# A change to a kernel

A Trainium2 kernel in raw Bass. Each change is traced through the code before it is run; then its result is given, and at the end why.

## The inputs

From the reference program:

~~~python
D_MODEL = 1024
BATCH = 1
SEQ = 512
DEPTH = 1
N_MIXERS = 2
N_ATTN_LAYERS = (DEPTH + N_MIXERS - 1) // N_MIXERS
N_FOURIER_LAYERS = DEPTH // N_MIXERS
N_DIFF_HEADS = 8
DIFF_HEAD_DIM = D_MODEL // N_DIFF_HEADS // 2
DIFF_V_DIM = 2 * DIFF_HEAD_DIM
Q_BLOCK = 128
N_FOURIER_GROUPS = 4
FOURIER_GROUP_DIM = D_MODEL // N_FOURIER_GROUPS
N_EXPERT_GROUPS = 4
EXPERTS_PER_GROUP = 4
N_EXPERTS = N_EXPERT_GROUPS * EXPERTS_PER_GROUP
EXPERT_TOP_K = 2
D_EXPERT = D_MODEL // 2
N_ADA = 6
ADA_INIT_SCALE = 0.5
EPS = 1e-6
DEPTH_2 = 2
N_ATTN_HEADS = 8
HEAD_DIM = D_MODEL // 16
ATTN_DIM = N_ATTN_HEADS * HEAD_DIM
FORGET_BIAS_MEAN = 3.0
POOL_WINDOWS = (2, 4, 8, 16)
N_POOL_GROUPS = len(POOL_WINDOWS)
POOL_GROUP_DIM = D_MODEL // 8
POOL_DIM = N_POOL_GROUPS * POOL_GROUP_DIM
EVEN_IN_DIM = 3 * ATTN_DIM + N_ATTN_HEADS + POOL_DIM
EVEN_MIX_DIM = ATTN_DIM + POOL_DIM
CONV_DIM = D_MODEL
CONV_WIDTH = 31
D_FF = 2816
FFN_CONV_WIDTH = 3
N_EVEN = (DEPTH_2 + 1) // 2
def setup_inputs(seed=0):
    out = dict(first_inputs(seed))
    for name, value in second_inputs(seed + 1).items():
        if name != "x":
            out[name + "_2"] = value
    return out
def setup_inputs(seed=0):
    import zlib
    import numpy as np
    out = dict(_drawn_inputs(seed))
    spreads = {}
    factors = {'norm_mix': 5.969,
     'norm_ffn': 4.306,
     'attn_lam_q1': 200.0,
     'attn_lam_k1': 53.16,
     'attn_lam_q2': 8.0,
     'attn_lam_k2': 8.0,
     'attn_subln': 6.316,
     'router_group_b': 8.0,
     'router_expert_b': 8.0,
     'even_q_norm_g_2': 6.118,
     'even_k_norm_g_2': 4.964,
     'odd_dw_b_2': 3.254,
     'odd_ln_b_2': 6.627,
     'ffn_conv_b_2': 3.172}
    for name, (base, spread) in spreads.items():
        noise = np.random.default_rng([zlib.crc32(name.encode()), seed]).standard_normal(out[name].shape)
        drawn = base * np.exp(spread * noise) if base else spread * noise
        out[name] = __import__('jax').numpy.asarray(drawn.astype(out[name].dtype))
    for name, factor in factors.items():
        out[name] = (out[name] * factor).astype(out[name].dtype)
    return out
~~~

## The kernel

This version passes the check below. Parts that the changes do not touch are left out, as marked.

~~~python
from contextlib import ExitStack
import concourse.bass as bass
from concourse import mybir
F32 = mybir.dt.float32
F32R = mybir.dt.float32r
I32 = mybir.dt.int32
U32 = mybir.dt.uint32
ALU = mybir.AluOpType
ACT = mybir.ActivationFunctionType
AX = mybir.AxisListType
P = 128
T = 512
NT = T // P
D = 1024
KC = D // P
H = 8
DH = 64
NE = 16
NG = 4
# ... lines 20 to 22 left out
FC = FF // P
WIN = (2, 4, 8, 16)
TAPS = 31
# ... lines 26 to 28 left out
PARTS_M = 6
AHEAD_M = 4
FIELDS = 5
# ... lines 32 to 40 left out
BIG = 1e30
# ... lines 42 to 52 left out
LAST_TAPS = TAPS - SHIFTS * LAST_SETS
# ... lines 54 to 82 left out
class Stream:
# ... lines 84 to 86 left out
        self.before = before
# ... lines 88 to 101 left out
    def split_lo(self, dve, i, c):
        s = c % SLOTS
        dve.wait_ge(self.hi_done, i * SLOTS + (c + 1))
        dve.tensor_tensor(self.lo[:, s, :], self.raw[:, s, :], self.hi[:, s, :].bitcast(F32),
                          ALU.subtract).then_inc(self.lo_done, 1)
# ... lines 107 to 113 left out
class ExpertStream:
# ... lines 115 to 124 left out
    def split_hi(self, act, base, lap, c):
        loaded, before = self.loaded[c % RING]
        act.wait_ge(loaded, lap * 16 + (before + 16 * (c // RING + 1)))
        act.wait_ge(self.used, base + (c + 1))
        act.activation(self.hi[c % PARTS_M], self.ring[:, c % RING], ACT.Copy).then_inc(self.hi_done, 1)
    def split_lo(self, dve, base, c):
        dve.wait_ge(self.hi_done, base + (c + 1))
        dve.tensor_tensor(self.lo[c % PARTS_M], self.ring[:, c % RING], self.hi[c % PARTS_M].bitcast(F32),
                          ALU.subtract).then_inc(self.lo_done, 1)
# ... lines 134 to 139 left out
def build(nc, a, out):
    ctx = ExitStack()
    with ctx:
        def sb(name, shape, dt=F32, stack=ctx):
            return stack.enter_context(nc.sbuf_tensor(name, shape, dt))
# ... lines 145 to 154 left out
        w_hi = sb("w_hi", [P, SLOTS, 1024], F32R)
        w_lo = sb("w_lo", [P, SLOTS, 1024], F32R)
# ... lines 157 to 163 stand in the diff
            pos_first = sb("pos_first", [P, P], stack=st)[:, 0:NT]
        sb("tmp_at", [P, 4, T])
# ... lines 166 to 171 left out
        at_p = tmp
        junk = sb("junk", [P, 2, P])
        std, rstd = junk[:, 0], junk[:, 1]
        w_r = sb("w_r", [P, KC, NG + NE])
        rounds = sb("rounds", [P, 1], I32)
        rounds_f = sb("rounds_f", [P, 4])
        iota_r = sb("iota_r", [P, P])
# ... lines 179 to 193 left out
        r4 = o_roots[:].rearrange("p a t h -> p (a t h)")[:, 0:12 * NT].rearrange("p (a t) -> p a t", t=NT)
# ... lines 195 to 244 left out
        with ExitStack() as st:
            with ExitStack() as st2:
                sb("h_tok_at", [P, KC * T], stack=st2)
                h_tok = sb("h_tok", [P, NT, D], stack=st2)
# ... lines 249 to 252 left out
            e_hi = sb("e_hi", [P, KC, P], F32R, stack=st)
            e_lo = sb("e_lo", [P, KC, P], F32R, stack=st)
# ... lines 255 to 263 left out
            onehot = sb("onehot", [P, 2, NT, P], F32R, stack=st)
            lg = sb("lg", [P, NT, NG + NE], stack=st)
            r44 = sb("r44", [P, 8, NT, 4], stack=st)
            r16 = sb("r16", [P, 3, NT, NE], stack=st)
            pos = sb("pos", [P, 2, NT], stack=st)
            gates = sb("gates", [P, 2, NT], stack=st)
            gate_parts = sb("gate_parts", [P, 2, 2 * NT], F32R, stack=st)
            numbers = sb("numbers", [P, 2, 2, NT], stack=st)
            slot_table = sb("slot_table", [P, NE, FIELDS], stack=st)
            slot_gate = sb("slot_gate", [P, NE], stack=st)
            slot_rows_f = sb("slot_rows_f", [P, 2, NE], stack=st)
            slot_rows = sb("slot_rows", [P, 2, NE], U32, stack=st)
            slot_late = sb("slot_late", [P, LATE * NT], stack=st)
# ... lines 277 to 283 stand in the diff
            r_tok = e_y0[:, 12 * (NG + NE):12 * (NG + NE) + NT]
            gain_diag = [(e_silu, e_hid)[k // 4][:, k % 4 * P:(k % 4 + 1) * P] for k in range(KC)]
            wr_part = e_y0[:, 0:KC * (NG + NE)].rearrange("p (k n) -> p k n", k=KC)
            wr_sum = e_y0[:, KC * (NG + NE):(KC + 1) * (NG + NE)]
        h_dram = nc.dram_tensor("h_dram", (T, D), F32, kind="Internal").ap()
        s_dram = nc.dram_tensor("s_dram", (1, D), F32, kind="Internal").ap()
# ... lines 290 to 296 stand in the diff
            return 0 if g >= CARRY else g % 2 * 2
# ... lines 298 to 301 left out
        def square_at(j):
            return tmp[:, j] if j < 4 else prod[:, j - 4]
        def sum_bank(n):
            return 2 if n == 4 else SSQ
        def head_step(g):
            return g // 8, g % 2, g % 8 // 2
        def turned_at(t):
            return (0, 2, 4, 0)[t]
# ... lines 310 to 316 left out
        def C(name, i=0, w=None):
            s = CONST[name]
            return const[:, s] if w is None else const[:, s.start + i:s.start + i + w]
# ... lines 320 to 329 left out
        in_const, in_x, in_x1, in_param, in_c = sems("in_const in_x in_x1 in_param in_c")
# ... lines 331 to 334 left out
        sm = ExpertStream(sem, a["w_m"], ring, [w_hi[:, s] for s in range(SLOTS)] + [m_hi[:, s] for s in range(PARTS_M - SLOTS)],
# ... lines 336 to 350 left out
        h_turned, h_tok_done, shift_done, h_stored, router_mm = sems("h_turned h_tok_done shift_done h_stored router_mm")
        wr_step, bias_mm, gain_diag_done, shift_in, std_split = sems("wr_step bias_mm gain_diag_done shift_in std_split")
# ... lines 353 to 358 stand in the diff
        y_evicted, scattered, y_free, y_added, y_turned = sems("y_evicted scattered y_free y_added y_turned")
        y_loaded = in_ada
        late_step, late_hi_done, late_lo_done = lam_step, std_split, route_sel
# ... lines 362 to 383 left out
        def shifted_rows(p, g, first, sets):
            n = SHIFTS * (sets - 1) + T
            rows = glu[32 * g:32 * (g + 1), p, first:first + n]
# ... lines 387 to 389 left out
        def _(sp):
# ... lines 391 to 439 left out
            n_rounds = sp.value_load(rounds[0:1, 0:1], min_val=1, max_val=NT)
# ... lines 441 to 498 left out
        def _(act):
# ... lines 500 to 533 left out
            def hi_parts(at, bias=None, after={}):
                for k in range(KC):
                    act.wait_ge(t_done, at + k + 1)
                    if bias is None:
                        ins = act.activation(h_hi[:, k], tmp[:, k % 4], ACT.Copy)
                    else:
                        ins = act.activation(h_hi[:, k], tmp[:, k % 4], ACT.Identity, bias=bias(k))
# ... lines 541 to 579 left out
            def evict_qk(c, bank):
                h, key = (c - KC) // 2, c % 2
# ... lines 582 to 647 left out
            def gain_diagonals():
                act.wait_ge(mod_done, KC + 1)
                for k in range(KC):
# ... lines 651 to 664 stand in the diff
                act.activation(h_tok[:, t].rearrange("p (b c) -> p b c", b=2), ps[:, turned_at(t):turned_at(t) + 2], ACT.Copy,
                               scale=r_tok[:, t:t + 1]).then_inc(h_tok_done, 1)
# ... lines 667 to 674 stand in the diff
                act.wait_ge(e_turned, n + 3)
                act.activation(e_hi[:].rearrange("p (b k) c -> p b (k c)", b=2), ps[:, 0:2], ACT.Copy).then_inc(e_hi_done, 1)
            def gate_silu(base, c, n):
                sm.multiplied(act, base, c)
                act.wait_ge(hid_done, n + 1)
                act.activation(e_silu[:], ps[:, 2], ACT.Silu).then_inc(silu_done, 1)
            def hidden_hi(n):
                act.wait_ge(hid_turned, n + 2)
                act.activation(hid_hi[:].rearrange("p f c -> p (f c)"), ps[:, 4], ACT.Copy).then_inc(hid_hi_done, 1)
            def evict_y(base, c, n, s):
                sm.multiplied(act, base, c)
                act.wait_ge(y_free, n + 1)
                act.activation(e_y[s][:].rearrange("p (b c) -> p b c", b=2), ps[:, 5:7], ACT.Copy).then_inc(y_evicted, 1)
# ... lines 688 to 701 left out
            with act.Fori(0, n_rounds) as r:
                base, lap = r * (12 * NE), r * NE
                for c in range(AHEAD_M):
# ... lines 705 to 713 stand in the diff
                        gate_silu(base, 3, r * NE)
                expert_tokens_hi(r * NE + 1)
# ... lines 716 to 721 left out
            act.wait_ge(y_evicted, n_rounds * NE + 1)
            for j in range(LATE):
                act.activation(late_hi[:, j], e_y[j][:], ACT.Copy).then_inc(late_hi_done, 1)
# ... lines 725 to 728 left out
            act.activation(std, rms_t[:, 0], ACT.Sqrt, bias=C("eps2"), scale=1.0 / D).then_inc(std_done, 1)
            act.activation(rms_t[:, 1], ps[:, SSQ, 0:P], ACT.Sqrt, bias=C("eps"), scale=1.0 / D).then_inc(std_done, 1)
            act.sem_inc(sq_done, KC)
            act.wait_ge(w2_in, 32)
            act.activation(wf_hi[:], w_f[:], ACT.Copy).then_inc(wf_hi_done, 1)
# ... lines 734 to 738 left out
            act.activation(negc[0:H], ps[0:H, 4], ACT.Copy).then_inc(f_copied, 1)
            sb_.multiplied(act, 0, SLOTS - 1)
            for t in range(NT):
                act.activation(v2[:, t], ps[:, t], ACT.Copy).then_inc(v2_done, 1)
# ... lines 743 to 833 left out
            def ffn_act(f, n, t_at, i0, c0):
                rms_std(n)
                sb_.split_hi(act, i0, c0 + AHEAD)
                def up(it, first):
                    for c in range(SLOTS):
# ... lines 839 to 843 left out
                        act.activation(tmp[:, c], ps[:, c], ACT.Identity,
                                       scale=PR_at("ffn_w", it, 6, 3 * p + (f * 2 + val) * 3 * FC + 2),
# ... lines 846 to 918 left out
        def _(pe):
# ... lines 920 to 1024 left out
            def values(g):
# ... lines 1026 to 1060 left out
            def turn_scaled(k, t):
                return pe.matmul(ps[:, turned_at(t) + k // 4, k % 4 * P:(k % 4 + 1) * P], x[:, k, t * P:(t + 1) * P],
                                 gain_diag[k], start=(k % 4 == 0), stop=False, skip_group_check=True)
# ... lines 1064 to 1102 left out
            for m in range(2, KC):
# ... lines 1104 to 1106 left out
                for k in range(KC):
# ... lines 1108 to 1112 left out
                    if m == 4 and k == 3:
                        pe.wait_ge(in_param, 48)
                        pe.wait_ge(wr_step, 4)
                        pe.wait_ge(gain_diag_done, KC)
# ... lines 1117 to 1126 left out
            pe.wait_ge(x_new, KC)
            logits(KC - 1)
# ... lines 1129 to 1150 stand in the diff
            pe.wait_ge(route_sel, 3)
            pe.matmul(ps[:, RB, 0:NT * NE], C("before"), r16[:, 0], start=True, stop=False, skip_group_check=True)
            for d in range(1, NT + 1):
# ... lines 1154 to 1160 stand in the diff
            def slots_of(made):
                pe.wait_ge(onehot_done, made)
                for b in range(2 * NT):
                    last = pe.matmul(ps[:, SSQ, 0:NE * FIELDS], onehot[:, b // NT, b % NT],
# ... lines 1165 to 1171 stand in the diff
                for k in range(KC):
                    last = pe.transpose(ps[:, k // 4, k % 4 * P:(k % 4 + 1) * P], e_x[s][:, k * P:(k + 1) * P], C("ident"))
# ... lines 1174 to 1189 stand in the diff
                        pe.wait_ge(e_lo_done, second_half)
                    sm.ready(pe, base, c0 + b)
                    for j in range(2):
                        hi, lo = sm.parts(c0 + b, j, FE)
                        k = 2 * b + j
                        pe.matmul(ps[:, bank], e_hi[:, k], hi, start=(k == 0), stop=False, skip_group_check=True)
                        pe.matmul(ps[:, bank], e_lo[:, k], hi, start=False, stop=False, skip_group_check=True)
                        last = pe.matmul(ps[:, bank], e_hi[:, k], lo, start=False, stop=(k == KC - 1), skip_group_check=True)
                    last.then_inc(sm.used, 1)
# ... lines 1199 to 1204 left out
            def expert_down(base, c0, n):
                pe.wait_ge(hid_lo_done, n + 2)
                pe.wait_ge(y_evicted, n + 1)
                for f in range(FEC):
# ... lines 1209 to 1215 left out
                    last.then_inc(sm.used, 1)
# ... lines 1217 to 1227 left out
            pe.sem_inc(sm.used, PARTS_M)
            pe.sem_inc(e_turned, 2)
            pe.sem_inc(hid_turned, 1)
            pe.wait_ge(rounds_done, 1)
            n_rounds = pe.value_load(rounds[0:1, 0:1], min_val=1, max_val=NT)
            with pe.Fori(0, n_rounds) as r:
                n = r * NE
                gather_first(r)
                pe.wait_ge(first_lo, r + 5)
                pe.wait_ge(silu_done, n + 1)
# ... lines 1238 to 1241 left out
                with pe.Fori(0, NE // 2 - 1) as m:
                    pe.wait_ge(e_lo_done, r * NE + m * 2 + 3)
                    expert_pe(r, m * 2 + 1, r * (NE // 2 - 1) + m, 1)
                    pe.wait_ge(e_lo_done, r * NE + m * 2 + 4)
                    expert_pe(r, m * 2 + 2, r * (NE // 2) + m + 1, 0)
                pe.wait_ge(e_lo_done, r * NE + (NE + 1))
                expert_pe(r, NE - 1, 0, 1)
# ... lines 1249 to 1255 stand in the diff
            pe.wait_ge(y_added, NT)
            for k in LAST_FIRST:
                for t in range(NT):
                    pe.matmul(ps[:, k, t * P:(t + 1) * P], y_tok[:, 0, t, k * P:(k + 1) * P], C("ident"), start=(t == 0),
# ... lines 1260 to 1573 left out
        def _(dve):
# ... lines 1575 to 1577 left out
            def normalise(h_at, gain, bias=None, after={}):
# ... lines 1579 to 1581 left out
                def lo(k):
# ... lines 1583 to 1585 left out
                    else:
                        ins = dve.scalar_tensor_tensor(out=h_lo[:, k], in0=tmp[:, k % 4], scalar=bias(k),
# ... lines 1588 to 1720 left out
            sa.split_lo(dve, 6, SLOTS - 1)
            dve.wait_ge(in_param, 48)
            dve.wait_ge(late_done, 2 * KC)
            dve.tensor_tensor(wr_part, w_r[:], mod[:, 3 * KC:4 * KC].unsqueeze(2).broadcast_to([P, KC, NG + NE]), ALU.mult)\
# ... lines 1725 to 1732 stand in the diff
                    if m < 7:
                        late_column(6 + LAM_STEPSS // 2 + n + (3 * m if m < 2 else 2 * m + 2))
# ... lines 1735 to 1737 left out
                if m == 2:
# ... lines 1739 to 1742 left out
                    dve.tensor_tensor(w_r[:], w_r[:], scale2[:].unsqueeze(2).broadcast_to([P, KC, NG + NE]), ALU.mult)\
                       .then_inc(wr_step, 1)
                sa.multiplied(dve, 6, m)
                dve.scalar_tensor_tensor(out=x[:, m], in0=ps[:, p_bank(m)], scalar=mod[:, 2 * KC + m:2 * KC + m + 1],
# ... lines 1747 to 1767 stand in the diff
                return tok_table[:, :, :, at:at + 2].rearrange("p b e f -> p f b e")
            def for_both(values):
                return values.unsqueeze(3).broadcast_to([P, 2, 2 * NT, NE])
            chosen_twice = chosen.unsqueeze(1).broadcast_to([P, 2, 2 * NT, NE])
            for n in range(3):
                link(dve.tensor_copy(numbers[:, n // 2, n % 2], C("tok")))
            link(dve.tensor_scalar(numbers[:, 1, 1], C("tok"), float(T), None, ALU.add))
# ... lines 1775 to 1780 stand in the diff
            dve.wait_ge(router_mm, 1)
# ... lines 1782 to 1804 stand in the diff
            link(dve.reciprocal(gates[:, 0], r4[:, 10]))
            link(dve.tensor_tensor(gates[:, 1], gates[:, 0], r4[:, 9], ALU.mult))
            gate = gates[:].rearrange("p n t -> p (n t)")
# ... lines 1808 to 1836 stand in the diff
                                  e_hi[:].bitcast(F32).rearrange("p (b k) c -> p b (k c)", b=2), ALU.subtract)\
                   .then_inc(e_lo_done, 1)
            def hidden_lo(n):
                dve.wait_ge(hid_hi_done, n + 1)
                dve.tensor_tensor(hid_lo[:].rearrange("p f c -> p (f c)"), ps[:, 4],
                                  hid_hi[:].bitcast(F32).rearrange("p f c -> p (f c)"), ALU.subtract).then_inc(hid_lo_done, 1)
            def hidden(base, c, n, e):
                dve.wait_ge(silu_done, n + 2)
# ... lines 1845 to 1862 left out
            dve.sem_inc(hid_done, 1)
            dve.sem_inc(hid_lo_done, 1)
            dve.sem_inc(e_lo_done, 1)
            dve.wait_ge(rounds_done, 1)
# ... lines 1867 to 1872 stand in the diff
                dve.wait_ge(slot_idx, r * 3 + 1)
                dve.scalar_tensor_tensor(out=slot_rows_f[:], in0=over(slot_table[:, :, 2], 1, [P, 2, NE]), scalar=-4096.0,
                                         in1=slot_table[:, :, 0:2].rearrange("p e f -> p f e"), op0=ALU.mult, op1=ALU.add)\
                   .then_inc(slot_idx, 1)
# ... lines 1877 to 1890 stand in the diff
                    sm.split_lo(dve, base, c)
# ... lines 1892 to 1897 left out
                dve.tensor_scalar(iota_r[:], iota_r[:], float(P), None, ALU.add).then_inc(iota_done, 1)
                dve.wait_ge(iota_done, r + 2)
                first_wanted()
                slots_wanted()
            dve.wait_ge(sm.lo_done, n_rounds * (12 * NE) + RING)
            dve.sem_inc(sb_.lo_done, SLOTS)
# ... lines 1904 to 1906 left out
            dve.wait_ge(y_loaded[NT - 1], 16 + 32)
# ... lines 1908 to 1919 stand in the diff
            for n, k in enumerate(LAST_FIRST):
# ... lines 1921 to 1923 left out
            sb_.split_lo(dve, 0, 0)
            dve.tensor_tensor(gain_e[:], PR("norm_final"), PR("even_norm"), ALU.mult)
            dve.wait_ge(sq_free, 4 + KC * 4)
            dve.tensor_scalar(rms_t[:, 3], ps[:, SSQ, 0:P], C("eps"), None, ALU.mult).then_inc(rms_step, 1)
            dve.wait_ge(rms_step, 1)
            dve.tensor_tensor(rms_t[:, 0], ps[:, SSQ, P:2 * P], rms_t[:, 3], ALU.add).then_inc(rms_step, 1)
            dve.wait_ge(std_done, 3)
            dve.reciprocal(rstd, std).then_inc(rstd_done, 1)
# ... lines 1932 to 1934 left out
            dve.tensor_tensor(wf_lo[:], w_f[:], wf_hi[:].bitcast(F32), ALU.subtract).then_inc(wf_done, 1)
# ... lines 1936 to 1945 left out
            dve.tensor_copy(sel[0:H, 0], const[0:H, CONST["ident"].start:CONST["ident"].start + 1].broadcast_to([H, P]))\
# ... lines 1947 to 2155 left out
            def last_taps():
# ... lines 2157 to 2159 left out
                for n in range(LAST_TAPS):
                    j = TAPS - LAST_TAPS + n
                    src, w, acc = glu[:, p, j:j + T], PR("dw_w", q * TAPS + j, 1), fresh[n % 2]
                    if n >= 2:
                        dve.wait_ge(dve_tap, before + n - 1)
                        ins = dve.scalar_tensor_tensor(out=conv[:, q] if n == LAST_TAPS - 1 else acc, in0=src, scalar=w, in1=acc,
                                                       op0=ALU.mult, op1=ALU.add)
                    elif n:
                        ins = dve.tensor_scalar(acc, src, w, None, ALU.mult)
                    else:
                        ins = dve.tensor_scalar(acc, src, w, PR("dw_b", q, 1), ALU.mult, ALU.add)
# ... lines 2171 to 2222 left out
            for k in range(KC):
# ... lines 2224 to 2230 left out
                if k == 1:
                    dve.wait_ge(hhi_done, 5 * KC + NG + 1)
                    dve.tensor_tensor(c_lo[:, 0], act_out[:, 0], c_hi[:, 0].bitcast(F32), ALU.subtract).then_inc(hlo_done, 1)
# ... lines 2234 to 2237 left out
        def _(pool):
            def settle(slot):
                return pool.tensor_tensor(pool_carrier[:, slot:slot + 1], C("one"), C("one"), ALU.mult)
            def add_squares(n):
                total = squares_of(n)
                for j in range(1, SUMMED):
# ... lines 2244 to 2246 left out
                    pool.tensor_tensor(total, tmp[:, 0] if j == 1 else total, tmp[:, j % 4], ALU.add).then_inc(sq_free, 2 if j == 1 else 1)
            pool.wait_ge(ada_step, 2 * 6)
            pool.memset(o[:, NT - 1], 0.0).then_inc(zeroed, 1)
# ... lines 2250 to 2256 stand in the diff
            pool.wait_ge(h_tok_done, NT)
            pool.memset(e_y[0][:], 0.0).then_inc(zeroed, 1)
# ... lines 2259 to 2271 left out
            def scatter(r, e, s, copied):
                pool.tensor_copy(dst_e[:, s:s + 1], column(slot_dst, e)).then_inc(idx_ready, 1)
                pool.wait_ge(idx_ready, copied)
                pool.wait_ge(y_evicted, r * NE + e + 2)
# ... lines 2276 to 2278 left out
            def scatter_late(r):
                pool.wait_ge(idx_ready, r * COPIES + 1)
                pool.wait_ge(y_evicted, r * NE + 1)
# ... lines 2282 to 2434 left out
    for name, key in (("ada_b", "ada_b"), ("norm_mix", "norm_mix"), ("norm_ffn", "norm_ffn"),
                      ("norm_final", "norm_final"), ("subln", "attn_subln"), ("even_norm", "even_norm_g_2"),
                      ("pool_scale", "even_pool_scale_2"), ("odd_norm", "odd_norm_g_2"), ("dw_b", "odd_dw_b_2"),
                      ("ln_g", "odd_ln_g_2"), ("ln_b", "odd_ln_b_2"), ("ffn_norm", "ffn_norm_g_2"),
                      ("ffn_b", "ffn_conv_b_2")):
# ... lines 2440 to 2476 left out
~~~

## The check

Each version is built for the chip and then run in the instruction-level simulator with its race detector on. The run must end, and the outputs must be finite and agree with the reference within bounds. A version can fail by a data race, a semaphore race, a deadlock, NaN or inf, wrong values, a read of memory that it has not written, or a refusal by the build. The simulator fills memory that was never written with NaN and refuses most reads of bytes that still belong to an earlier tile.

## Change 1, to the kernel above

~~~diff
--- before.py
+++ after.py
@@ -157,7 +157,7 @@
         with ExitStack() as st:
             tmp = sb("tmp", [P, 4, T], stack=st)
         with ExitStack() as st:
-            sb("first_of_at", [P, T], stack=st)
+            std_parts = sb("std_parts", [P, NT, P], F32R, stack=st)
             first_of = sb("first_of", [P, NT, P], F32R, stack=st)
             tok_table = sb("tok_table", [P, 2 * NT, NE, FIELDS], F32R, stack=st)
             pos_of = sb("pos_of", [P, 2, NT, NE], stack=st)
@@ -277,7 +277,9 @@
             dst_late = sb("dst_late", [P, LATE], U32, stack=st)
             slot_src, slot_dst = slot_rows[:, 0], slot_rows[:, 1]
             shift_read, shift_rows = e_x[1], e_y[1]
-            std_of = tmp[:, 0].rearrange("p (t c) -> p t c", t=NT)
+            row_kind = slot_table[:, 0:2].rearrange("p e f -> p (e f)")
+            hi_rows, lo_rows, with_hi = row_kind[:, 4:6], row_kind[:, 6:8], row_kind[:, 8:10]
+            std_lo_row, shift_lo_row = lo_rows[:, 1:2], lo_rows[:, 0:1]
             token_at = slot_late[:, 0:LATE * NT].rearrange("p (e t) -> p e t", e=LATE)
             late_hi, late_lo = m_hi, m_lo
             router_c = e_y0[:, 10 * (NG + NE):11 * (NG + NE)]
@@ -290,7 +292,7 @@
         y_dram = nc.dram_tensor("y_dram", (2 * T + LATE, D), F32, kind="Internal").ap()
         c_dram = nc.dram_tensor("c_dram", (H, T), F32, kind="Internal").ap()
         ps = ctx.enter_context(nc.psum_tensor("ps", [P, 8, T], F32))
-        SSQ, RB = 7, 6
+        SSQ, RB, FIRST = 7, 6, 4
         def o_bank(h):
             return SSQ if h < 5 or h == H - 1 else h - 5
         def s_bank(g):
@@ -353,6 +355,8 @@
         route, route_sel, route_exp, rounds_done = sems("route route_sel route_exp rounds_done")
         onehot_done, slots_done, slot_idx, iota_done, idx_ready = sems("onehot_done slots_done slot_idx iota_done idx_ready")
         first_turned, first_hi, first_lo = lam_mm, bias_mm, wr_step
+        rows_known, std_hi_done, row_parts = route, shift_in, gain_diag_done
+        ROW_STEPS = 5
         e_turned, e_hi_done, e_lo_done = sems("e_turned e_hi_done e_lo_done")
         silu_done, hid_done, hid_turned, hid_hi_done, hid_lo_done = sems(
             "silu_done hid_done hid_turned hid_hi_done hid_lo_done")
@@ -651,14 +655,19 @@
                     act.activation(gain_diag[k], C("ident"), ACT.Copy, scale=scale2[:, k:k + 1]).then_inc(gain_diag_done, 1)
             def shift_by_chunks():
                 act.wait_ge(shift_in, 32)
-                act.activation(shift_rows[:].rearrange("q (k p) -> q k p", k=KC), shift_read[:].rearrange("q (p k) -> q k p", k=KC),
-                               ACT.Copy).then_inc(shift_done, 1)
+                act.wait_ge(rows_known, ROW_STEPS)
+                by_chunks = shift_read[:].rearrange("q (p k) -> q k p", k=KC)
+                act.activation(e_hi[:], by_chunks, ACT.Copy).then_inc(shift_done, 1)
+                act.activation(shift_rows[:].rearrange("q (k p) -> q k p", k=KC), by_chunks, ACT.Copy, scale=shift_lo_row)\
+                   .then_inc(shift_done, 1)
             split_and_square(sa, 6, 0, KC - AHEAD, 1, 0, 2, {3: gain_diagonals, 6: shift_by_chunks})
             rms_std(1)
             act.wait_ge(std_done, 2)
-            for t in range(NT):
-                act.activation(std_of[:, t], std, ACT.Copy, scale=C("pick", t * P, 1)).then_inc(std_split, 1)
+            act.activation(std_parts[:, 0], std, ACT.Copy).then_inc(std_hi_done, 1)
+            act.activation(rstd, std, ACT.Copy, scale=std_lo_row).then_inc(std_hi_done, 1)
             act.activation(scrap[:, 1:2], ones[:, 0:1], ACT.Exp)
+            act.sem_inc(silu_done, 1)
+            act.sem_inc(y_evicted, 1)
             act.wait_ge(rstd_done, 2)
             for t in range(NT):
                 act.wait_ge(h_turned, t + 1)
@@ -667,8 +676,6 @@
                 if t < 2:
                     act.wait_ge(route_sel, t + 1)
                     act.activation((r44[:, 1], r4[:, 9])[t], (r44[:, 0], r4[:, 8])[t], ACT.Exp).then_inc(route_exp, 1)
-            act.sem_inc(silu_done, 1)
-            act.sem_inc(y_evicted, 1)
             act.wait_ge(rounds_done, 1)
             n_rounds = act.value_load(rounds[0:1, 0:1], min_val=1, max_val=NT)
             def expert_tokens_hi(n):
@@ -705,9 +712,9 @@
                     sm.split_hi(act, base, lap, c)
                     if c == 1:
                         act.wait_ge(first_turned, r + 2)
-                        act.activation(e_hi[:, 0:KC // 2].rearrange("p k c -> p (k c)"), ps[:, 0], ACT.Copy).then_inc(first_hi, 1)
+                        act.activation(e_hi[:, 0:KC // 2].rearrange("p k c -> p (k c)"), ps[:, FIRST], ACT.Copy).then_inc(first_hi, 1)
                 act.wait_ge(e_turned, r * NE + 3)
-                act.activation(e_hi[:, KC // 2:].rearrange("p k c -> p (k c)"), ps[:, 1], ACT.Copy).then_inc(e_hi_done, 1)
+                act.activation(e_hi[:, KC // 2:].rearrange("p k c -> p (k c)"), ps[:, FIRST + 1], ACT.Copy).then_inc(e_hi_done, 1)
                 for c in range(8):
                     sm.split_hi(act, base, lap, c + AHEAD_M)
                     if c == 5:
@@ -1129,22 +1136,23 @@
             rms_sum(1, KC - 1)
             for t in range(2):
                 turn_scaled(KC - 1, t)
-            for k in range(KC // 2):
-                turn_scaled(k, 2)
             pe.wait_ge(std_done, 2)
             pe.matmul(ps[:, SSQ, R_AT:R_AT + NT], std, C("pick").rearrange("p (t c) -> p t c", t=NT)[:, :, 0], start=True,
                       stop=True, skip_group_check=True).then_inc(rb_done, 1)
-            for k in range(KC // 2, KC):
+            for k in range(KC // 2):
                 turn_scaled(k, 2)
-            pe.wait_ge(shift_done, 1)
+            pe.wait_ge(row_parts, KC + 2)
             def add_shift(t):
-                pe.wait_ge(std_split, t + 1)
+                rows = slice(32 * t, 32 * (t + 1))
                 for b in range(2):
-                    last = pe.matmul(ps[:, turned_at(t) + b], std_of[:, t], shift_rows[:, b * T:(b + 1) * T], start=False,
+                    last = pe.matmul(ps[:, turned_at(t) + b], std_parts[rows, 1], e_lo[rows, b * NT:(b + 1) * NT], start=False,
                                      stop=True, skip_group_check=True)
                 last.then_inc(h_turned, 1)
             add_shift(0)
             add_shift(1)
+            for k in range(KC // 2, KC):
+                turn_scaled(k, 2)
+            add_shift(2)
             pe.wait_ge(h_tok_done, 1)
             for k in range(KC // 2):
                 turn_scaled(k, 3)
@@ -1154,7 +1162,6 @@
                 last = pe.matmul(ps[:, RB, d * NE:(NT + 1) * NE], ones[:], r16[:, 0, 0:NT + 1 - d], start=False,
                                  stop=(d == NT), skip_group_check=True)
             last.then_inc(router_mm, 1)
-            add_shift(2)
             for k in range(KC // 2, KC):
                 turn_scaled(k, 3)
             add_shift(3)
@@ -1165,7 +1172,6 @@
                                      tok_table[:, b].rearrange("p e f -> p (e f)"), start=(b == 0), stop=(b == 2 * NT - 1),
                                      skip_group_check=True)
                 last.then_inc(slots_done, 1)
-            slots_of(2)
             def turn_tokens(pair, n, s):
                 pe.wait_ge(fetched[s], pair * 16 + 16)
                 pe.wait_ge(e_lo_done, n + 1)
@@ -1174,16 +1180,19 @@
                 last.then_inc(e_turned, 1)
             def gather_first(r):
                 n = r * NE
-                pe.wait_ge(h_tok_done, NT)
-                pe.wait_ge(onehot_done, r * 3 + 3)
-                pe.wait_ge(e_lo_done, n + 1)
+                pe.wait_ge(onehot_done, r * 3 + 1)
+                pe.wait_ge(y_evicted, n + 1)
                 for b in range(2):
                     for t in range(NT):
+                        if b == 0:
+                            pe.wait_ge(h_tok_done, max(t + 1, 3))
                         for j in range(KC // 2):
                             k = b * (KC // 2) + j
-                            last = pe.matmul(ps[:, b, j * P:(j + 1) * P], h_tok[:, t, k * P:(k + 1) * P], first_of[:, t].bitcast(F32),
+                            last = pe.matmul(ps[:, FIRST + b, j * P:(j + 1) * P], h_tok[:, t, k * P:(k + 1) * P], first_of[:, t].bitcast(F32),
                                              start=(t == 0 and j == 0), stop=(t == NT - 1), skip_group_check=True)
                     last.then_inc(e_turned if b else first_turned, 1)
+                    if b == 0:
+                        slots_of(r * 3 + 3)
             def expert_in(base, c0, bank, second_half=None):
                 for b in range(4):
                     if b == 2 and second_half is not None:
@@ -1249,7 +1258,6 @@
                 turn_hidden(r * NE + (NE - 1))
                 unread(2)
                 expert_down(r * (12 * NE), 12 * NE - 4, r * NE + (NE - 1))
-                slots_of(r * 3 + 6)
             pe.wait_ge(sm.used, n_rounds * (12 * NE) + PARTS_M)
             pe.sem_inc(sb_.used, SLOTS)
             pe.wait_ge(y_evicted, n_rounds * NE + 1)
@@ -1725,8 +1733,28 @@
                .then_inc(wr_step, 1)
             dve.wait_ge(wr_step, 1)
             dve.tensor_reduce(out=wr_sum, in_=wr_part.rearrange("p k n -> p n k"), axis=AX.X, op=ALU.add).then_inc(wr_step, 1)
+            steps = [0]
+            def step(ins):
+                steps[0] += 1
+                ins.then_inc(route, 1)
+                return steps[0]
+            def link(ins):
+                dve.wait_ge(route, step(ins))
+            dve.wait_ge(in_const, 16)
+            link(dve.tensor_reduce(out=row_kind[:, 0:4], in_=C("ident").rearrange("p (t c) -> p c t", t=NT)[:, 0:4], axis=AX.X,
+                                   op=ALU.add))
+            link(dve.tensor_tensor(hi_rows, row_kind[:, 1:3], row_kind[:, 0:1].broadcast_to([P, 2]), ALU.add))
+            link(dve.tensor_tensor(lo_rows, row_kind[:, 1:3], row_kind[:, 3:4].broadcast_to([P, 2]), ALU.add))
+            link(dve.tensor_tensor(with_hi[:, 0:1], hi_rows[:, 0:1], std_lo_row, ALU.subtract))
+            link(dve.tensor_tensor(with_hi[:, 1:2], hi_rows[:, 1:2], shift_lo_row, ALU.subtract))
             for m in range(KC):
                 c = m + AHEAD
+                if m == KC - 1:
+                    dve.wait_ge(shift_done, 2)
+                    dve.wait_ge(gain_diag_done, KC)
+                    dve.scalar_tensor_tensor(out=e_lo[:].rearrange("p k c -> p (k c)"),
+                                             in0=e_hi[:].bitcast(F32).rearrange("p k c -> p (k c)"), scalar=with_hi[:, 1:2],
+                                             in1=shift_rows[:], op0=ALU.mult, op1=ALU.add).then_inc(row_parts, 1)
                 if SLOTS <= c < 2 * SLOTS:
                     sa.split_lo(dve, 6, c)
                 for n in range(3 if m < 2 else 2):
@@ -1747,21 +1775,10 @@
                                          in1=x[:, m], op0=ALU.mult, op1=ALU.add).then_inc(x_new, 1)
             dve.sem_inc(sm.lo_done, RING)
             dve.sem_inc(t_done, KC)
-            steps = [0]
-            def link(ins):
-                steps[0] += 1
-                ins.then_inc(route, 1)
-                dve.wait_ge(route, steps[0])
             def over(ap, axis, shape):
                 return ap.unsqueeze(axis).broadcast_to(shape)
             T4, G4 = [P, NT, 4], [P, NT, NG, 4]
             pri = over(C("pri"), 1, T4)
-            def first_max(values, top, key, key_max, onehot_out):
-                link(dve.tensor_reduce(out=top, in_=values, axis=AX.X, op=ALU.max))
-                link(dve.tensor_tensor(key, values, over(top, 2, T4), ALU.is_equal))
-                link(dve.tensor_tensor(key, key, pri, ALU.mult))
-                link(dve.tensor_reduce(out=key_max, in_=key, axis=AX.X, op=ALU.max))
-                link(dve.tensor_tensor(onehot_out, key, over(key_max, 2, T4), ALU.is_equal))
             TN, TE = [P, NT, NG + NE], [P, NT, NE]
             chosen = r16[:, 1:3].rearrange("p n t e -> p (n t) e")
             def fields(at):
@@ -1775,6 +1792,9 @@
             for j in range(LATE):
                 link(dve.tensor_scalar(dst_late[:, j:j + 1], C("tok")[:, 0:1], FAR, float(2 * T + j), ALU.mult, ALU.add))
             dve.tensor_scalar(iota_r[:], C("iota"), 1.0, None, ALU.add).then_inc(iota_done, 1)
+            dve.wait_ge(std_hi_done, 32 + 2)
+            dve.scalar_tensor_tensor(out=std_parts[:, 1], in0=std_parts[:, 0].bitcast(F32), scalar=with_hi[:, 0:1], in1=rstd,
+                                     op0=ALU.mult, op1=ALU.add).then_inc(row_parts, 1)
             dve.wait_ge(rb_done, 2)
             dve.reciprocal(r_tok, ps[:, SSQ, R_AT:R_AT + NT]).then_inc(rstd_done, 1)
             dve.wait_ge(rstd_done, 2)
@@ -1782,23 +1802,81 @@
             link(dve.tensor_tensor(lg[:], ps[:, RB, 0:NT * (NG + NE)].rearrange("p (t n) -> p t n", t=NT), over(r_tok, 2, TN),
                                    ALU.mult))
             link(dve.tensor_tensor(lg[:], lg[:], over(router_c, 1, TN), ALU.add))
-            group, choice1, choice2 = r44[:, 3], r44[:, 6], r44[:, 7]
-            first_max(lg[:, :, 0:NG], r4[:, 0], r44[:, 2], r4[:, 1], group)
-            dve.tensor_tensor(r44[:, 0], lg[:, :, 0:NG], over(r4[:, 0], 2, T4), ALU.subtract).then_inc(route_sel, 1)
-            link(dve.tensor_tensor(r16[:, 0].rearrange("p t (g e) -> p t g e", g=NG),
-                                   lg[:, :, NG:].rearrange("p t (g e) -> p t g e", g=NG), over(group, 3, G4), ALU.mult))
-            link(dve.tensor_reduce(out=r44[:, 4], in_=r16[:, 0].rearrange("p t (g e) -> p t e g", g=NG), axis=AX.X,
-                                   op=ALU.add))
-            first_max(r44[:, 4], r4[:, 4], r44[:, 2], r4[:, 5], choice1)
-            link(dve.scalar_tensor_tensor(out=r44[:, 5], in0=choice1, scalar=-BIG, in1=r44[:, 4], op0=ALU.mult, op1=ALU.add))
-            first_max(r44[:, 5], r4[:, 6], r44[:, 2], r4[:, 7], choice2)
-            dve.tensor_tensor(r4[:, 8], r4[:, 6], r4[:, 4], ALU.subtract).then_inc(route_sel, 1)
-            for n, choice in ((1, choice1), (2, choice2)):
-                link(dve.tensor_tensor(r16[:, n].rearrange("p t (g e) -> p t g e", g=NG), over(group, 3, G4),
-                                       over(choice, 2, G4), ALU.mult))
+            def by_group(values):
+                return values.rearrange("p t (g e) -> p t g e", g=NG)
+            def by_four(values):
+                return values.rearrange("p t (g e) -> p (t g) e", g=NG)
+            def each(values):
+                return over(values.rearrange("p t g -> p (t g)"), 2, [P, NT * NG, 4])
+            group, group_top, group_key, group_max = r44[:, 3], r4[:, 0], r44[:, 2], r4[:, 1]
+            tops, tops2, key_max = r44[:, 4], r44[:, 6], r44[:, 5]
+            key, choice1, choice2 = r16[:, 0], r16[:, 1], r16[:, 2]
+            rest = pos_of[:, 0]
+            pri_all = over(C("pri"), 1, [P, NT * NG, 4])
+            all_lg, group_lg = by_group(lg[:, :, NG:]), lg[:, :, 0:NG]
+            dve.tensor_reduce(out=tops, in_=all_lg, axis=AX.X, op=ALU.max).then_inc(route, 1)
+            step_a = steps[0] + 1
+            steps[0] = step_a
+            step_g = step(dve.tensor_reduce(out=group_top, in_=group_lg, axis=AX.X, op=ALU.max))
+            dve.wait_ge(route, step_a)
+            step_a = step(dve.tensor_tensor(by_group(key), all_lg, over(tops, 3, G4), ALU.is_equal))
+            dve.wait_ge(route, step_g)
+            step_g = step(dve.tensor_tensor(group_key, group_lg, over(group_top, 2, T4), ALU.is_equal))
+            dve.wait_ge(route, step_a)
+            step_a = step(dve.tensor_tensor(by_four(key), by_four(key), pri_all, ALU.mult))
+            dve.wait_ge(route, step_g)
+            step_g = step(dve.tensor_tensor(group_key, group_key, pri, ALU.mult))
+            dve.wait_ge(route, step_a)
+            step_a = step(dve.tensor_reduce(out=key_max, in_=by_group(key), axis=AX.X, op=ALU.max))
+            dve.wait_ge(route, step_g)
+            step_g = step(dve.tensor_reduce(out=group_max, in_=group_key, axis=AX.X, op=ALU.max))
+            dve.wait_ge(route, step_a)
+            step_a = step(dve.tensor_tensor(by_four(choice1), by_four(key), each(key_max), ALU.is_equal))
+            dve.wait_ge(route, step_g)
+            step_g = step(dve.tensor_tensor(group, group_key, over(group_max, 2, T4), ALU.is_equal))
+            dve.wait_ge(route, step_a)
+            step_a = step(dve.scalar_tensor_tensor(out=by_group(rest), in0=by_group(choice1), scalar=-BIG, in1=all_lg, op0=ALU.mult,
+                                                   op1=ALU.add))
+            dve.tensor_tensor(r44[:, 0], group_lg, over(group_top, 2, T4), ALU.subtract).then_inc(route_sel, 1)
+            dve.wait_ge(route, step_a)
+            step_a = step(dve.tensor_reduce(out=tops2, in_=by_group(rest), axis=AX.X, op=ALU.max))
+            step_g = step(dve.tensor_tensor(by_group(choice1), by_group(choice1), over(group, 3, G4), ALU.mult))
+            dve.wait_ge(route, step_a)
+            step_a = step(dve.tensor_tensor(by_four(key), by_four(rest), each(tops2), ALU.is_equal))
+            step_g = step(dve.tensor_tensor(r44[:, 7], tops2, tops, ALU.subtract))
+            dve.wait_ge(route, step_a)
+            step_a = step(dve.tensor_tensor(by_four(key), by_four(key), pri_all, ALU.mult))
+            dve.wait_ge(route, step_g)
+            step_g = step(dve.tensor_tensor(r44[:, 7], r44[:, 7], group, ALU.mult))
+            dve.wait_ge(route, step_a)
+            step_a = step(dve.tensor_reduce(out=key_max, in_=by_group(key), axis=AX.X, op=ALU.max))
+            dve.wait_ge(route, step_g)
+            dve.tensor_reduce(out=r4[:, 8], in_=r44[:, 7], axis=AX.X, op=ALU.add).then_inc(route_sel, 1)
+            dve.wait_ge(route, step_a)
+            link(dve.tensor_tensor(by_four(choice2), by_four(key), each(key_max), ALU.is_equal))
+            link(dve.tensor_tensor(by_group(choice2), by_group(choice2), over(group, 3, G4), ALU.mult))
             dve.tensor_tensor(r16[:, 0], r16[:, 1], r16[:, 2], ALU.add).then_inc(route_sel, 1)
-            link(dve.tensor_tensor(fields(0), chosen_twice, for_both(numbers[:].rearrange("p f n t -> p f (n t)")), ALU.mult))
-            link(dve.tensor_copy(tok_table[:, :, :, 2], chosen))
+            step(dve.tensor_tensor(fields(0), chosen_twice, for_both(numbers[:].rearrange("p f n t -> p f (n t)")), ALU.mult))
+            step(dve.tensor_copy(tok_table[:, :, :, 2], chosen))
+            dve.wait_ge(router_mm, 2)
+            step_a = step(dve.tensor_reduce(out=rounds_f[:, 0:1], in_=ps[:, RB, NT * NE:(NT + 1) * NE], axis=AX.X, op=ALU.max))
+            step_g = step(dve.scalar_tensor_tensor(out=pos_first, in0=ps[:, RB, 0:NT * NE].rearrange("p (t e) -> p t e", t=NT)[:, :, 0],
+                                                   scalar=1.0, in1=r16[:, 0, :, 0], op0=ALU.add, op1=ALU.mult))
+            dve.wait_ge(route, step_a)
+            link(dve.tensor_scalar(rounds_f[:, 1:2], rounds_f[:, 0:1], float(P), 1.0, ALU.is_gt, ALU.add))
+            for n in (2, 3):
+                link(dve.scalar_tensor_tensor(out=rounds_f[:, n:n + 1], in0=rounds_f[:, 0:1], scalar=float(n * P),
+                                              in1=rounds_f[:, n - 1:n], op0=ALU.is_gt, op1=ALU.add))
+            dve.tensor_copy(rounds[:], rounds_f[:, 3:4]).then_inc(rounds_done, 1)
+            def slots_wanted():
+                for n in range(2):
+                    dve.tensor_tensor(onehot[:, n], over(pos[:, n], 2, [P, NT, P]), over(iota_r[:], 1, [P, NT, P]),
+                                      ALU.is_equal).then_inc(onehot_done, 1)
+            def first_wanted():
+                dve.tensor_tensor(first_of[:], over(pos_first, 2, [P, NT, P]), over(iota_r[:], 1, [P, NT, P]),
+                                  ALU.is_equal).then_inc(onehot_done, 1)
+            dve.wait_ge(iota_done, 1)
+            first_wanted()
             dve.wait_ge(route_exp, 2)
             link(dve.tensor_reduce(out=r4[:, 2], in_=r44[:, 1], axis=AX.X, op=ALU.add))
             link(dve.scalar_tensor_tensor(out=r4[:, 10], in0=r4[:, 9], scalar=1.0, in1=r4[:, 2], op0=ALU.add, op1=ALU.mult))
@@ -1808,29 +1886,12 @@
             link(dve.tensor_copy(gate_parts[:, 0], gate))
             link(dve.tensor_tensor(gate_parts[:, 1], gate, gate_parts[:, 0].bitcast(F32), ALU.subtract))
             link(dve.tensor_tensor(fields(3), chosen_twice, for_both(gate_parts[:].bitcast(F32)), ALU.mult))
-            dve.wait_ge(router_mm, 2)
             link(dve.scalar_tensor_tensor(out=pos_of[:].rearrange("p n t e -> p n (t e)"),
                                           in0=ps[:, RB, 0:NT * NE].unsqueeze(1).broadcast_to([P, 2, NT * NE]), scalar=1.0,
                                           in1=r16[:, 1:3].rearrange("p n t e -> p n (t e)"), op0=ALU.add, op1=ALU.mult))
             link(dve.tensor_reduce(out=pos[:].rearrange("p n t -> p (n t)"), in_=pos_of[:].rearrange("p n t e -> p (n t) e"),
                                    axis=AX.X, op=ALU.add))
-            link(dve.tensor_tensor(pos_first, pos_of[:, 0, :, 0], pos_of[:, 1, :, 0], ALU.add))
-            def slots_wanted():
-                for n in range(2):
-                    dve.tensor_tensor(onehot[:, n], over(pos[:, n], 2, [P, NT, P]), over(iota_r[:], 1, [P, NT, P]),
-                                      ALU.is_equal).then_inc(onehot_done, 1)
-            def first_wanted():
-                dve.tensor_tensor(first_of[:], over(pos_first, 2, [P, NT, P]), over(iota_r[:], 1, [P, NT, P]),
-                                  ALU.is_equal).then_inc(onehot_done, 1)
-            dve.wait_ge(iota_done, 1)
             slots_wanted()
-            link(dve.tensor_reduce(out=rounds_f[:, 0:1], in_=ps[:, RB, NT * NE:(NT + 1) * NE], axis=AX.X, op=ALU.max))
-            link(dve.tensor_scalar(rounds_f[:, 1:2], rounds_f[:, 0:1], float(P), 1.0, ALU.is_gt, ALU.add))
-            for n in (2, 3):
-                link(dve.scalar_tensor_tensor(out=rounds_f[:, n:n + 1], in0=rounds_f[:, 0:1], scalar=float(n * P),
-                                              in1=rounds_f[:, n - 1:n], op0=ALU.is_gt, op1=ALU.add))
-            dve.tensor_copy(rounds[:], rounds_f[:, 3:4]).then_inc(rounds_done, 1)
-            first_wanted()
             def expert_tokens_lo(n):
                 dve.wait_ge(e_hi_done, n + 1)
                 dve.tensor_tensor(e_lo[:].rearrange("p (b k) c -> p b (k c)", b=2), ps[:, 0:2],
@@ -1867,6 +1928,10 @@
             n_rounds = dve.value_load(rounds[0:1, 0:1], min_val=1, max_val=NT)
             with dve.Fori(0, n_rounds) as r:
                 base = r * (12 * NE)
+                sm.split_lo(dve, base, 0)
+                dve.wait_ge(first_hi, r + 2)
+                dve.tensor_tensor(e_lo[:, 0:KC // 2].rearrange("p k c -> p (k c)"), ps[:, FIRST],
+                                  e_hi[:, 0:KC // 2].bitcast(F32).rearrange("p k c -> p (k c)"), ALU.subtract).then_inc(first_lo, 1)
                 dve.wait_ge(slots_done, r + 1)
                 dve.wait_ge(idx_ready, r * COPIES + 1)
                 dve.tensor_copy(slot_table[:].rearrange("p e f -> p (e f)"), ps[:, SSQ, 0:NE * FIELDS]).then_inc(slot_idx, 1)
@@ -1877,14 +1942,10 @@
                 dve.wait_ge(slot_idx, r * 3 + 2)
                 dve.tensor_scalar(slot_rows[:], slot_rows_f[:], 4096.0, None, ALU.add).then_inc(slot_idx, 1)
                 dve.tensor_tensor(slot_gate[:], slot_table[:, :, 3], slot_table[:, :, 4], ALU.add)
-                sm.split_lo(dve, base, 0)
                 sm.split_lo(dve, base, 1)
-                dve.wait_ge(first_hi, r + 2)
-                dve.tensor_tensor(e_lo[:, 0:KC // 2].rearrange("p k c -> p (k c)"), ps[:, 0],
-                                  e_hi[:, 0:KC // 2].bitcast(F32).rearrange("p k c -> p (k c)"), ALU.subtract).then_inc(first_lo, 1)
                 sm.split_lo(dve, base, 2)
                 dve.wait_ge(e_hi_done, r * NE + 1)
-                dve.tensor_tensor(e_lo[:, KC // 2:].rearrange("p k c -> p (k c)"), ps[:, 1],
+                dve.tensor_tensor(e_lo[:, KC // 2:].rearrange("p k c -> p (k c)"), ps[:, FIRST + 1],
                                   e_hi[:, KC // 2:].bitcast(F32).rearrange("p k c -> p (k c)"), ALU.subtract).then_inc(e_lo_done, 1)
                 sm.split_lo(dve, base, 3)
                 for c in range(4, 8 + AHEAD_M):
@@ -1908,12 +1969,12 @@
             dve.wait_ge(y_added, NT - 1)
             dve.tensor_tensor(y_tok[:, 0, NT - 1], y_tok[:, 0, NT - 1], y_tok[:, 1, NT - 1], ALU.add).then_inc(y_added, 1)
             dve.wait_ge(late_step, 5 + NT)
-            dve.wait_ge(slots_done, n_rounds + 1)
+            dve.wait_ge(slots_done, n_rounds)
             for j in range(LATE):
                 dve.tensor_tensor(onehot[:, j], over(token_at[:, j], 2, [P, NT, P]), over(C("iota"), 1, [P, NT, P]),
                                   ALU.is_equal).then_inc(late_lo_done, 1)
             for j in range(LATE):
-                dve.wait_ge(late_hi_done, NT + j + 1)
+                dve.wait_ge(late_hi_done, j + 1)
                 dve.tensor_tensor(late_lo[:, j], e_y[j][:], late_hi[:, j].bitcast(F32), ALU.subtract).then_inc(late_lo_done, 1)
             gain = over(PR("norm_final"), 2, [P, KC, 32])
             dve.tensor_tensor(gain_sq, gain, gain, ALU.mult)
@@ -2250,7 +2311,7 @@
             pool.sem_inc(idx_ready, 1)
             pool.wait_ge(x_new, 1)
             pool.memset(e_x[0][:], 0.0).then_inc(zeroed, 1)
-            pool.wait_ge(shift_done, 1)
+            pool.wait_ge(shift_done, 2)
             pool.memset(e_x[1][:], 0.0).then_inc(zeroed, 1)
             pool.wait_ge(rounds_done, 1)
             n_rounds = pool.value_load(rounds[0:1, 0:1], min_val=1, max_val=NT)
~~~

### Trace

1. Hunks in order.
 - `std_parts` [P,4,128] F32R takes the place of the placeholder `first_of_at` (2048 bytes each), over `tmp[:, 0]`.
 - `row_kind` and its views are laid in `slot_table[:, 0:2]` (10 floats). `FIRST`=4.
 - Aliases: `rows_known`=route, `std_hi_done`=shift_in, `row_parts`=gain_diag_done.
 - ACT: `shift_by_chunks` writes `e_hi` and masked `shift_rows`; std gets a hi part and a masked copy in `rstd`; the `silu_done`/`y_evicted` seeds move up; first-gather reads move to banks 4,5.
 - PE: `add_shift` contracts 32 rows; t=2 work is reordered; `gather_first` goes to banks 4,5 with `slots_of` inside it.
 - DVE: row kinds, `e_lo`, `std_parts[:, 1]`, a rewritten router, an earlier `rounds`/`first_wanted`, and a reordered round head.
 - Late counts: `slots_done` n_rounds, `late_hi_done` j+1. Pool waits `shift_done` 2.

2. Space. The overlay holds 2048+2048+2560+512 bytes plus `pos_first` 512 = 7680, within `tmp`'s 8192. Nothing grows.

3. Row algebra. `ident` seen as "p c t", first four c, summed over t, gives k_c = 1 where p%32==c.
 - `hi_rows` = (k0+k1, k0+k2); `lo_rows` = (k1+k3, k2+k3).
 - `std_lo_row` = k2+k3 and `shift_lo_row` = k1+k3, so `with_hi` = (k0+k1−k2−k3, k0+k2−k1−k3).
 - `std_parts[:, 1]`: rows 0,1 hold hi and rows 2,3 hold std−hi. `e_lo`: rows 0,2 hold hi and rows 1,3 hold shift−hi. Other rows are 0.
 - The four products sum to (hi+lo)(hi+lo). This needs `std` constant over each 32-row group and the shift in every row of `shift_read`. The unseen writers decide that; the [P,P] `std` holding 512 tokens with a one-row `pick` agrees with it.

4. Is `add_shift` legal? lhsT is [32,128] at partitions 32t, rhs [32,4,128] = 512 columns: one bank, both F32R. The Trainium skill's TensorE page allows tile positions 0/32/64/96. Its PSUM page forbids different row tiles concurrently in one bank: tile 0 writes banks 0,1; tile 1 banks 2,3; tile 2 banks 4,5. Tile 3 reuses 0,1 only after `pe.wait_ge(h_tok_done, 1)`. The `turn_scaled` matmuls before them span all row groups, share a row group with each tile, and complete in program order. No two row tiles overlap on a bank.

5. Semaphores of the shift. The ACT hook waits `shift_in` 32 and route 5; DVE makes exactly five `link`s before the m loop. At m=7 DVE waits `shift_done` 2. Can that be circular? Hook 6 needs the sixth chunk, which DVE finished at m=5, and `late_column` stops at m<7, so the shift needs nothing from m=7. `gain_diag_done` is KC by hook 3, then +1 for `e_lo`, +1 for `std_parts`: PE's KC+2. `shift_in` is 32 from DMA, awaited by ACT before its own +2: DVE's 34.

6. `rstd` as scratch: ACT writes it after `std_done` 2, DVE reads it after 34. `std_parts[:, 0]` overwrites `tmp[:, 0]` where `std_of` was written, after the same wait. `slot_table`, `e_hi` and `e_lo` are written earlier than before; whatever shared their bytes in the attention phase is left out. `e_y0` and `e_silu` of that stack are already used there, but this does not settle it.

7. Removed block: PE's `shift_done` wait. DVE now reads `shift_rows` and `e_hi` after `shift_done` 2, and `row_parts` passes that on to PE. Pool's wait of 2 covers both ACT reads of `e_x[1]`.

8. Router. `tops` takes step 6's role by hand: `step_a = steps[0] + 1`, stored back, so counts match.
 - `choice1` is rewritten in place by the group mask. Has `rest` finished reading it? `wait_ge(route, step_a)` for `rest` stands before the `tops2` reduce and so before the mask. `group` has a lower step number, so it is complete too.
 - `key` is refilled after `tops2`, and its earlier readers are waited for. `r44[:, 7]` = (tops2−tops)·group, awaited through `step_g` before the sum into `r4[:, 8]`: the old difference of top two.
 - `choice2` is linked twice, then `r16[:, 0]` is written with `route_sel` 3. Increments remain three, so `late_lo_done` keeps its base.

9. `pos_first` reads `r16[:, 0]`, whose writer increments no route. `dve.wait_ge(router_mm, 2)` closes it, as PE issues that after `route_sel` 3. (rank+1)·(c1+c2) equals the old sum. The following `link`s have higher counts than `pos_first`, so `first_wanted` sees it complete.

10. `rounds_done` now precedes DVE's `pos_of` read of bank 6. Could PE's y matmul reach bank 6 first? PE must pass `slots_of(r * 3 + 3)` in the gather, which needs `onehot_done` 3, after the linked `pos_of` and `pos`. Ordered.

11. Onehot counts. Initial: first 1, slots 3. Round 0 end: first 4, slots 6. `gather_first` waits 1, 4, 7 and slots wait 3, 6, 9. With two rounds the last set is made but unread, and `slots_done` ends at 2 = n_rounds. DVE then reuses `onehot` with no PE reader pending.

12. Banks 4,5. Round 0: t=2 was evicted, since `max(t + 1, 3)` makes the first matmul wait for three. At t=3 it waits 4, so banks 0,1 and `h_tok` are finished. Round 1: `y_evicted` 17 = seed 1 + 16 covers bank 5; bank 4's readers finished before `expert_down` passed its `hid_lo_done`. Before `turn_hidden` rewrites bank 4, `first_lo` r+5 holds PE. Bank 5 of the gather is read by DVE before `e_lo_done`, which `expert_in` needs at its second half.

13. Seeds moved up: `silu_done` 1 and `y_evicted` 1 do not imply that `h_tok` is evicted. The gather's `h_tok_done` 4 shows that for PE; Pool's clearing waits `h_tok_done` NT itself.

14. Round head cycle: DVE waits `first_hi` (ACT, after gather half one), then `slots_done`; PE's `slots_of` needs `onehot` from before the loop or the previous round's end. ACT's `split_hi` 0,1 need no later DVE step. No cycle.

15. `late_hi_done` lost its NT `std_split` increments, and DVE's wait became j+1. An unseen PE wait on it cannot be judged.

16. Forecast: no printed line fails. The riskiest access is the gather into banks 4,5 under early `rounds_done` and seeds, closed by `max(t + 1, 3)` and `y_evicted` n+1. Remaining doubt lies in the early use of `e_hi`, `e_lo` and `slot_table`, whose neighbours are unseen.

Verdict before the run: it passes the check (chance of passing: 75 in 100).

### Result

The version passed the check. It also gave the right result on a Trainium2 chip.

## Why change 1 passed

A near version failed with a data race:

~~~text
PsumBankConflict: PSUM bank conflict (core 0): PE WRITE(ps) and the earlier Activation READ(ps) both use PSUM bank 4, partitions 0-31, and nothing orders them: the earlier instruction is Activation instruction #252 and engine PE is only synchronized with Activation instructions through #248.
Prior Instruction I-1202 : ACT Activation wait:S[h_turned]>=3 out=[dt.float32@h_tok_set+2048:[[4096, 128], [1, 1024]]] in=[dt.float32@ps_set+2048:[[4096, 128], [1, 1024]], 0, dt.float32@e_y0_set+242:[[1024, 128], [1, 1]], 0] func=ActivationFunctionType.Copy  update:S[h_tok_done]++1
[cut]
~~~

From that version to this one:

~~~diff
--- before.py
+++ after.py
@@ -1186,5 +1186,5 @@
                     for t in range(NT):
                         if b == 0:
-                            pe.wait_ge(h_tok_done, t + 1)
+                            pe.wait_ge(h_tok_done, max(t + 1, 3))
                         for j in range(KC // 2):
                             k = b * (KC // 2) + j
@@ -1975,5 +1975,5 @@
                                   ALU.is_equal).then_inc(late_lo_done, 1)
             for j in range(LATE):
-                dve.wait_ge(late_hi_done, NT + j + 1)
+                dve.wait_ge(late_hi_done, j + 1)
                 dve.tensor_tensor(late_lo[:, j], e_y[j][:], late_hi[:, j].bitcast(F32), ALU.subtract).then_inc(late_lo_done, 1)
             gain = over(PR("norm_final"), 2, [P, KC, 32])
~~~

The likeliest break was the first gather's move from banks 0 and 1 to `FIRST` and `FIRST + 1`, banks 4 and 5. `turned_at` gives `(0, 2, 4, 0)`, so the turned tokens of t=2, not yet scaled by `r_tok`, stand in those banks until ACT evicts them with the third increment of `h_tok_done`. The gather's first matmul, at t=0, overwrites bank 4.

In the near version that matmul waited only for `h_tok_done` of 1. The message names the pair: a PE write and ACT's read waiting `S[h_turned]>=3` and raising `h_tok_done`, both on bank 4, with nothing ordering them. Here `pe.wait_ge(h_tok_done, max(t + 1, 3))` makes the first matmul wait for the third eviction, which reads banks 4 and 5. At t=3 the wait is 4. In later rounds `y_evicted` and PE's earlier waits order the reuse.

The rule comes from the message and from the Trainium skill's PSUM page: two engines on one bank and quadrant need a semaphore between them.

The other differing line, `late_hi_done` at `j + 1`, matches the removal of the four `std_split` increments that the alias carried. No message shows what the old count would do: not run separately.

The trace in hindsight. The forecast was right. Step 12 decided it: "t=2 was evicted, since `max(t + 1, 3)` makes the first matmul wait for three". That is the line the near version lacked. Step 8 is false in one detail: `tops` is not the sixth step of `route`. The `link`s of `numbers`, `dst_late` and `lg` come after the five row links and before it. Its conclusion that the counts match holds, because `steps[0] + 1` is stored back.

Step 15 recounted the DVE wait, since NT increments of `std_split` go and NT leaves the wait, and left open only an unseen PE wait. Steps 3, 6 and 15 leaned on left-out lines: the contents of `std` and `shift_read`, the neighbours of `e_hi`, `e_lo` and `slot_table`, and the late waits. The pass settles these for the check, and the right result on the chip agrees.

To carry over. When a matmul target moves to other PSUM banks, list every earlier access to those banks by another engine and check that the first write, not just the loop's last trip, comes behind a wait that covers that access.
